# A change to a kernel

A Trainium2 kernel in raw Bass. Each change is traced through the code before it is run; then its result is given, and at the end why.

## The inputs

From the reference program:

~~~python
D_MODEL = 2048
BATCH = 1
SEQ = 128
DEPTH = 1
DEC_BATCH = 1
DEC_SEQ = 256
PAST_LEN = 128
GRID_W = 64
HEAD_DIM = 128
Q_BLOCK = 128
EPS = 1e-6
ROPE_THETA = 10000.0
DA_HEADS = 4
DA_DH = HEAD_DIM // 2
LRU_WIDTH = 512
LRU_BLOCKS = 4
LRU_BS = LRU_WIDTH // LRU_BLOCKS
LRU_C = 8.0
CONV_W = 4
CONV_LEFT = 2
NA_HEADS = 4
NA_ROWS = 8
NA_COLS = 16
GQA_Q_HEADS = 4
GQA_KV_HEADS = 2
IN_SPLITS = (DA_HEADS * HEAD_DIM, DA_HEADS * HEAD_DIM, DA_HEADS * HEAD_DIM,
             LRU_WIDTH, LRU_WIDTH,
             NA_HEADS * HEAD_DIM, NA_HEADS * HEAD_DIM, NA_HEADS * HEAD_DIM,
             GQA_Q_HEADS * HEAD_DIM, GQA_KV_HEADS * HEAD_DIM, GQA_KV_HEADS * HEAD_DIM)
IN_WIDTH = sum(IN_SPLITS)
MIX_WIDTH = DA_HEADS * HEAD_DIM + LRU_WIDTH + NA_HEADS * HEAD_DIM + GQA_Q_HEADS * HEAD_DIM
FFN_HIDDEN = ((8 * D_MODEL // 3 + 255) // 256) * 256
kernel_name = "hybrid_diffusion_parallel_heads_step"
~~~

The reference program's inputs, by name, type and shape:

~~~text
x_prompt: float32 [1, 128, 2048]
x_sample: float32 [1, 256, 2048]
cache_diff_kv: float32 [1, 1, 2, 128, 4, 128]
state_rglru: float32 [1, 1, 2, 512]
cache_na_kv: float32 [1, 1, 2, 128, 4, 128]
cache_gqa_kv: float32 [1, 1, 2, 128, 2, 128]
c: float32 [1, 2048]
c_ctx: float32 [2048]
w_mod: float32 [1, 2048, 12288]
b_mod: float32 [1, 12288]
norm_g: float32 [1, 4, 2048]
w_in: float32 [1, 2048, 5120]
diff_lambda_w: float32 [1, 4, 64]
lru_conv_w: float32 [1, 4, 512]
lru_conv_b: float32 [1, 512]
lru_gate_w: float32 [1, 2, 2, 4, 128, 128]
lru_gate_b: float32 [1, 2, 2, 512]
lru_lambda: float32 [1, 2, 512]
na_rpb: float32 [1, 4, 15, 31]
gqa_qk_g: float32 [1, 2, 128]
w_out: float32 [1, 2048, 2048]
w_ffn_in: float32 [1, 2048, 11264]
w_ffn_out: float32 [1, 5632, 2048]
~~~

## The kernel

This version passes the check below. Parts that the changes do not touch are left out, as marked.

~~~python
from contextlib import ExitStack
import numpy as np
import concourse.bass as bass
from concourse import mybir
F32 = mybir.dt.float32
F32R = mybir.dt.float32r
ALU = mybir.AluOpType
ACT = mybir.ActivationFunctionType
AX_X = mybir.AxisListType.X
P = 128
D = 2048
CTX, LAT = 128, 256
TB = (CTX + LAT) // P
T = CTX + LAT
KD = D // P
NC = 512
KG = 4
HD = 128
IN_W = 5120
IN_N = IN_W // NC
FFN = 5632
FFN_N = FFN // NC
FK = FFN // P
MOD_N = 6 * D // NC
EPS = 1e-6
LAM_INIT = 0.8 - 0.6 * 1.0
GRID_W = 64
BX, DQ, BG, DK, DV, AQ, AK, AV, CQ, CK, CV = 0, 512, 1024, 1536, 1792, 2048, 2560, 3072, 3584, 4096, 4608
IN_BLOCKS = [3, 8, 4, 9, 0, 1, 2, 5, 6, 7]
RAW = 6
RING = 2
HK = KG // 2
KH = KD // 2
KG2 = FK // KG
EARLY = 4
IN_STEPS = IN_N * KG
# ... lines 37 to 43 stand in the diff
    if s < IN_STEPS:
        return ("in",) + in_step(s)
    if s < STEPS:
# ... lines 47 to 65 stand in the diff
N_TILES = len(PLAN)
TILE = {key: t for t, key in enumerate(PLAN)}
GEMM_NO, MOD_NO = {}, {}
# ... lines 69 to 75 stand in the diff
UNITS = [(kind, h, tb) for kind, h in HEADS for tb in range(TB)]
NU = len(UNITS)
A0, C0 = 12, 24
FIRST_GAP = 87
def attention_gaps():
# ... lines 81 to 83 left out
    gaps[base - 2].append((2, "K", 0))
    gaps[base - 1].append((2, "Q", 0))
    for hd, (kind, h) in enumerate(HEADS):
        if kind == "A":
# ... lines 88 to 90 left out
        for tb in range(TB):
            u = TB * hd + tb
            gaps[base + s_at[tb]].append((3, "S", u))
            gaps[base + p_at[tb]].append((1, "P", u))
            gaps[base + v_at[tb]].append((0, "V", u))
        if hd + 1 < len(HEADS):
            if HEADS[hd + 1] not in (("D", 1), ("D", 3)):
                gaps[base + 1].append((2, "K", hd + 1))
# ... lines 99 to 102 left out
    for h in range(4):
        conv[TB * IN_STEPS + h] = ("D", h)
        conv[TB * IN_STEPS + 18 + h] = ("A", h)
# ... lines 106 to 108 left out
for _g in sorted(GAPS):
    for _task in GAPS[_g]:
        if _task[0] in ("P", "K", "Q"):
            T_NO[_task] = len(T_LIST)
            T_LIST.append(_task)
CONV_NO = {_key: _i for _i, (_g, _key) in enumerate(sorted(CONV.items()))}
A_SCALE = {TB * IN_STEPS + 14 + _h: _h for _h in range(4)}
K_SLOT = [0, 0, 1, 1] + [hd % 2 for hd in range(4, 12)]
# ... lines 117 to 119 left out
NA_OFF = 3
NA_RHO = 7
PADW = 48 + 31 + 48
# ... lines 123 to 128 stand in the diff
    RW0 = X0 + TB * D * 4
    HI0 = RW0 + RAW * KG * NC * 4
    H0 = HI0 + RING * KG * NC * 4
    U0 = H0 + 2 * KD * T * 4
    P0 = U0 + FK * T * 4
    def at(name, shape, off, dt=F32):
        return nc.alloc_sbuf_tensor_at(name, shape, dt, offset=base + off)
    x_sb = at("x_sb", [P, TB, D], X0)
    xT = at("xT", [P, KD, T], X0)
# ... lines 138 to 148 left out
    qT = [at(f"qT{s}", [P, T], X0 + 4096 + s * 1536) for s in range(2)]
    pT = at("pT", [P, T], X0 + 7168)
    pb = [at(f"pb{s}", [P, T], X0 + 8704 + s * 1536) for s in range(2)]
    kvA = at("kvA", [P, 2, 512], X0 + 11776)
    kvD = at("kvD", [P, 2, 256], U0 + 55296)
    nabias = at("nabias", [P, 4, 2, 4, GRID_W], U0 + 12288)
    kvC = at("kvC", [P, 2, 512], U0 + 20480)
    rows_st = at("rows_st", [8, P], X0 + 15872)
    raw = at("raw", [P, RAW, KG, NC], RW0)
    whi = at("whi", [P, 2 * RING, HK * NC], HI0, F32R)
    wlo = at("wlo", [P, 2 * RAW, HK * NC], RW0, F32R)
    h_hi = at("h_hi", [P, KD, T], H0, F32R)
    h_lo = at("h_lo", [P, KD, T], H0 + KD * T * 4, F32R)
    j_hi = [at(f"j_hi{s}", [P, KG, T], H0 + s * 12288, F32R) for s in range(2)]
    j_lo = [at(f"j_lo{s}", [P, KG, T], H0 + s * 12288 + 6144, F32R) for s in range(2)]
    y2 = at("y2", [P, TB, D], H0 + KD * T * 4)
    ppad = at("ppad", [GRID_W, 4 * NA_RHO, PADW], H0 + 34816)
    sq = at("sq", [P, KD, T], U0)
    xnT = at("xnT", [P, KD, T], U0 + 12288)
    ysq = at("ysq", [P, 4 * TB, NC], U0 + 12288)
# ... lines 169 to 174 stand in the diff
    rows2 = at("rows2", [P, P], U0 + 57856)
    silu = at("silu", [P, 2, 2, KD], U0 + 58368)
    U = at("U", [P, IN_N, TB, NC], U0)
    pool_t = at("pool_t", [P, 768], U0 + 61440)
    gw = at("gw", [P, 4, P], U0 + 64512)
# ... lines 180 to 185 stand in the diff
    pc2 = at("pc2", [P, P], P0 + 1536)
    modc = at("modc", [P, 96, 2], P0 + 2048)
    stat = at("stat", [P, 2 * KD + 30], P0 + 2816)
    modrow = at("modrow", [P, NC], P0 + 3072)
    diag = at("diag", [P, KG, P], P0 + 3072)
# ... lines 191 to 206 left out
    with ExitStack() as ctx:
        ps = [ctx.enter_context(nc.psum_tensor(f"ps{b}", [P, NC], F32)) for b in range(8)]
        sem = lambda name: ctx.enter_context(nc.semaphore(name))
        raw_in = [sem(f"raw_in{s}") for s in range(RAW)]
        w_hi, w_lo, w_used, m_used = sem("w_hi"), sem("w_lo"), sem("w_used"), sem("m_used")
        par_in, par2_in, x_in, tab_in = sem("par_in"), sem("par2_in"), sem("x_in"), sem("tab_in")
        xp_zero = sem("xp_zero")
        sp_a, sp_e = sem("sp_a"), sem("sp_e")
        par_t, par_cp = sem("par_t"), sem("par_cp")
        silu_t, stat_ok = sem("silu_t"), sem("stat_ok")
        sq_done, rs_done, xn_done = sem("sq_done"), sem("rs_done"), sem("xn_done")
        sq_sum, ms_ps, ms_ok, dg3_ok, rb_ps = sem("sq_sum"), sem("ms_ps"), sem("ms_ok"), sem("dg3_ok"), sem("rb_ps")
        xt_ps = sem("xt_ps")
        h_f, h_hs, h_ls = sem("h_f"), sem("h_hs"), sem("h_ls")
        stat_z, mod_row, mod_tr = sem("stat_z"), sem("mod_row"), sem("mod_tr")
        mod_col, acc_ps, part_a, part_d, u_done, y_done = (sem(n) for n in ("mod_col", "acc_ps", "part_a", "part_d", "u_done", "y_done"))
        l_setup, gw_in = sem("l_setup"), sem("gw_in")
        l_tr, l_xp, l_xc = sem("l_tr"), sem("l_xp"), sem("l_xc")
        l_gate, l_tanh, l_q, l_a, l_tq = sem("l_gate"), sem("l_tanh"), sem("l_q"), sem("l_a"), sem("l_tq")
        l_s, l_mu = sem("l_s"), sem("l_mu")
        l_g1, l_g2, l_gg, l_y = sem("l_g1"), sem("l_g2"), sem("l_gg"), sem("l_y")
        dch, pch = sem("dch"), sem("pch")
        rpb_w, bias_in, bias_ok, nd_sq = sem("rpb_w"), sem("bias_in"), sem("bias_ok"), sem("nd_sq")
        kvd_in, kva_in, kvc_in = sem("kvd_in"), sem("kva_in"), sem("kvc_in")
        lam_p, lam_e, lam_ok = sem("lam_p"), sem("lam_e"), sem("lam_ok")
        rope_ok, mb_hi, mb_lo = sem("rope_ok"), sem("mb_hi"), sem("mb_lo")
        st_t, st_cp = sem("st_t"), sem("st_cp")
        sc_ps, mx, ex, pr = sem("sc_ps"), sem("mx"), sem("ex"), sem("pr")
        t_ps, t_cp, pv_ps, o_ev = sem("t_ps"), sem("t_cp"), sem("pv_ps"), sem("o_ev")
        rc_ok, ss_ok, ra_ok, oa_sc = sem("rc_ok"), sem("ss_ok"), sem("ra_ok"), sem("oa_sc")
        cv_ps, cv_hi, cv_lo = sem("cv_ps"), sem("cv_hi"), sem("cv_lo")
        dg_ok, g_ps, y_part, y_add, y_cp, y_g = (sem(n) for n in ("dg_ok", "g_ps", "y_part", "y_add", "y_cp", "y_g"))
        y_sq, o_ps, x1_ok, x1_in = sem("y_sq"), sem("o_ps"), sem("x1_ok"), sem("x1_in")
        out_st, gate_ok = sem("out_st"), sem("gate_ok")
# ... lines 241 to 246 stand in the diff
            return U[:, col // NC, tb, col % NC:col % NC + w]
        def u3(col, w):
            return U[:, col // NC, :, col % NC:col % NC + w]
# ... lines 250 to 253 left out
        def vblocks(kind, h, tb):
            col = {"A": AV + h * HD, "C": CV + h * HD, "D": DV + h // 2 * HD}[kind]
            if tb == 0:
                return [u1(0, col, HD)]
            hk = h if kind != "D" else h // 2
            cache = {"A": kvA, "C": kvC, "D": kvD}[kind][:, 1, hk * HD:(hk + 1) * HD]
            return [cache, u1(1, col, HD), u1(2, col, HD)]
        def nsoft(kind):
            return 2 if kind == "A" else 1
        KBASE = {"A": 0, "C": 8, "D": 12}
        QCOL = {"A": AQ, "C": CQ, "D": DQ}
# ... lines 265 to 267 left out
        def score_bank(u, j):
            return 4 + j if UNITS[u][0] == "A" else 4 + u % 2
        def probs(u, j):
            return pb[j] if UNITS[u][0] == "A" else pb[u % 2]
        def probs_free(u):
            return T_NO["P", u - 1 if UNITS[u][0] == "A" or u == C0 else u - 2] + 1
        def used(*key):
            return 2 * GEMM_NO[TILE[key]] + 2
# ... lines 276 to 283 left out
        for st in range(STEPS):
            if st < EARLY * KG or st >= IN_STEPS or st % KG == KG - 1:
# ... lines 286 to 289 left out
        def _(sp):
            sp.dma_start(rows1[0:16, :], c.rearrange("a (k p) -> (a k) p", p=P)).then_inc(par_in, 16)
            sp.dma_start(rows1[16:32, :], c_ctx.rearrange("(k p) -> k p", p=P)).then_inc(par_in, 16)
            sp.dma_start(rows1[32:128, :], b_mod.rearrange("a (k p) -> (a k) p", p=P)).then_inc(par_in, 16)
            sp.dma_start(ident[:, :], ident_d).then_inc(par_in, 16)
            for t in range(N_TILES):
# ... lines 296 to 301 stand in the diff
                    i = GATES_AT[PLAN[t]]
                    if i:
                        sp.wait_ge(l_gate, 4 * i)
                    sp.dma_start(gw[:, :, :], gate_w.rearrange("a d g n c e -> (a n) c (d g) e")[i]).then_inc(gw_in, 16)
                sp.dma_start(raw[:, t % RAW].rearrange("p k n -> p (k n)"), wst[t]).then_inc(raw_in[t % RAW], 16)
            for tb in range(TB):
                for b in range(2):
                    part = slice(D // 2 * b, D // 2 * (b + 1))
                    sp.wait_ge(fin, 2 * tb + b + 1)
                    sp.dma_start(y_p[0, :, part] if tb == 0 else y_s[0, (tb - 1) * P:tb * P, part], x_sb[:, tb, part]).then_inc(out_st, 16)
            sp.wait_ge(out_st, 2 * TB * 16)
        @block.scalar
        def _(act):
            def hi(*key):
                t = TILE[key]
                g = GEMM_NO[t]
                act.wait_ge(raw_in[t % RAW], 16 * (t // RAW + 1))
                for b in range(2):
                    if g >= RING:
                        act.wait_ge(w_used, 2 * (g - RING) + b + 1)
                    nc.scalar.activation(whi[:, 2 * (g % RING) + b], raw[:, t % RAW, HK * b:HK * b + HK].rearrange("p k n -> p (k n)"),
# ... lines 323 to 328 left out
            def acc_ready(s, tb):
                if tb < TB - 1:
                    act.wait_ge(acc_ps, 2 * ENDS[s] + tb + 1)
                else:
                    act.wait_ge(w_used, used(*step_key(s)))
# ... lines 334 to 343 left out
            for src in (norm_g.rearrange("a j (k p) -> (a j k) p", p=P),
# ... lines 345 to 349 left out
                act.dma_start(rows2[row:row + src.shape[0], :], src).then_inc(par2_in, 16)
                row += src.shape[0]
            act.wait_ge(par_t, 1)
            nc.scalar.activation(pc1[:, :], ps[4][:, 0:128], ACT.Copy).then_inc(par_cp, 1)
# ... lines 354 to 359 stand in the diff
            nc.scalar.activation(spt[:, 8:16], spt[:, 0:8], ACT.Exp, scale=-1.0).then_inc(sp_e, 1)
            act.wait_ge(x_in, 16)
            for q in range(4):
                nc.scalar.activation(sq[:, KG * q:KG * q + KG, :], xT[:, KG * q:KG * q + KG, :], ACT.Square).then_inc(sq_done, 1)
            def h_high(ks, done, src):
                for k in ks:
                    act.wait_ge(h_f, done + k + 1)
                    nc.scalar.activation(h_hi[:, k, :], src[:, k, :], ACT.Copy).then_inc(h_hs, 1)
# ... lines 368 to 371 left out
            def lru_in(i):
# ... lines 373 to 377 left out
                nc.scalar.activation(XP[:, 2 + L0:2 + L0 + LAT], ps[4][:, CTX:T], ACT.Copy)
                nc.scalar.activation(BGT[:, 0:T], ps[5][:, 0:T], ACT.Copy).then_inc(l_xp, 1)
            def lru_tanh(i):
# ... lines 381 to 383 left out
                nc.scalar.activation(GG[:, 0:T], GT[:, 0:T], ACT.Tanh, scale=0.7978845608028654).then_inc(l_g2, 1)
            def lru_gates(i):
                for g in range(4):
                    d, kind = g % 2, g // 2
                    act.wait_ge(l_gate, i * 4 + g + 1)
                    nc.scalar.activation((RT, II)[kind][d][:, 0:LW], ps[4 + g][:, 0:LW], ACT.Tanh,
                                         bias=hb[:, i + 8 * d + 4 * kind:i + 8 * d + 4 * kind + 1],
                                         scale=0.5).then_inc(l_tanh, 1)
                lru_tanh(i)
                for d in range(2):
                    act.wait_ge(l_q, i * 2 + d + 1)
                    nc.scalar.activation(AA[d][:, 0:LW], RT[d][:, 0:LW], ACT.Exp, scale=-1.0).then_inc(l_a, 1)
                    nc.scalar.activation(TT[d][:, 0:LW], RT[d][:, 0:LW], ACT.Tanh).then_inc(l_tq, 1)
            def lru_sqrt(i):
                for d in range(2):
                    act.wait_ge(l_s, i * 2 + d + 1)
                    nc.scalar.activation(TT[d][:, 0:LW], TT[d][:, 0:LW], ACT.Sqrt, scale=2.0).then_inc(l_mu, 1)
            def norm_squares(heads, col, sl0, done):
                for a in range(TB * heads):
                    if done + a >= 6:
                        act.wait_ge(nd_sq, done + a - 5)
                    nc.scalar.activation(pool_t[:, P * ((done + a) % 6):P * ((done + a) % 6) + P], u1(a // heads, col + a % heads * HD, HD),
                                         ACT.Square, accum_out=nds[:, sl0 + a:sl0 + a + 1]).then_inc(nd_sq, 1)
            def t_out(task):
                kind, what = task
                act.wait_ge(t_ps, T_NO[task] + 1)
                if kind == "P":
# ... lines 411 to 413 left out
                    dst, w = pT[:, 0:w], w
                elif kind == "K":
# ... lines 416 to 419 left out
                    dst, w = kT[K_SLOT[what]][:, :], 4 * P
                else:
                    if what > 1:
                        act.wait_ge(sc_ps, TB * (what - 1))
                    dst, w = qT[what % 2][:, :], T
                nc.scalar.activation(dst, ps[6][:, 0:w], ACT.Copy).then_inc(t_cp, 1)
            def exponent(u):
# ... lines 427 to 432 left out
                for j in range(nsoft(kind)):
                    ins = nc.scalar.activation(probs(u, j)[:, 0:w],
                                               probs(u, j)[:, 0:w] if local else ps[score_bank(u, j)][:, 0:w], ACT.Exp,
                                               bias=negm[:, 2 * (u % 2) + j:2 * (u % 2) + j + 1],
                                               scale=1.0 if local else (0.125 if kind == "A" else HD ** -0.5),
                                               accum_out=psm[:, 2 * (u % 4) + j:2 * (u % 4) + j + 1])
                ins.then_inc(ex, 1)
            def group_out(s, tb):
# ... lines 441 to 455 left out
                elif s >= STEPS - OUT_N:
                    n = s % OUT_N
                    act.wait_ge(y_add, TB * (s - IN_STEPS - OUT_N) + tb + 1)
                    if n == 0 and tb == 0:
                        act.wait_ge(stored, 7 * 16)
                        act.wait_ge(cv_lo, 12)
                    nc.scalar.activation(ysq[:, TB * n + tb, :], y1[n][:, tb, :], ACT.Square,
                                         scale=D ** -0.5, accum_out=yss[:, 4 * tb + n:4 * tb + n + 1]).then_inc(y_sq, 1)
            def gap(s, tb):
# ... lines 465 to 473 left out
                for what, u in GAPS[g]:
                    if what == "V" and UNITS[u][0] == "A":
# ... lines 476 to 479 left out
                        nc.scalar.activation(junk[a % 3][:, :], q_of(u), ACT.Square, accum_out=ssA[:, a:a + 1]).then_inc(ss_ok, 1)
# ... lines 481 to 483 left out
                if g in CONV:
                    kind, h = CONV[g]
                    act.wait_ge(cv_ps, CONV_NO[kind, h] + 1)
                    nc.scalar.activation(h_hi[:, KBASE[kind] + h, :], ps[3][:, 0:T], ACT.Copy).then_inc(cv_hi, 1)
                if s >= STEPS - OUT_N:
                    group_out(s, tb)
            for s in range(STEPS):
                i, phase = (s - EARLY * KG) // 3, (s - EARLY * KG) % 3
                lru = 0 <= i < 4
                m, kgs = mod_tiles(s)
# ... lines 494 to 517 left out
                if s in (IN_STEPS - 2, IN_STEPS - 1):
                    act.wait_ge(w_used, used("in", IN_N - 1, 1))
# ... lines 520 to 525 left out
            def y_out(y, n, last):
                act.wait_ge(w_used, last)
                for tb in range(TB):
                    b = ps[3 * (n % 2) + tb]
                    nc.scalar.activation(y[:, tb, n * NC:(n + 1) * NC], b[:, :], ACT.Copy).then_inc(y_cp, 1)
                    ins = nc.scalar.activation(b[:, :], b[:, :], ACT.Square, scale=D ** -0.5,
                                               accum_out=yss[:, 4 * tb + n:4 * tb + n + 1])
                ins.then_inc(y_done, 1)
            gap(STEPS - 1, 2)
            for tb in range(TB):
                for b in range(2):
                    act.wait_ge(x1_ok, 2 * tb + b + 1)
                    nc.scalar.activation(dump[:, 2 * tb + b, :], x_sb[:, tb, D // 2 * b:D // 2 * (b + 1)], ACT.Square,
                                         scale=D ** -0.5, accum_out=xsh[:, 2 * tb + b:2 * tb + b + 1]).then_inc(sq_done, 1)
            hi("up", 0, 1)
            h_high(range(KD), KD, xnT)
            for f in range(FK):
# ... lines 543 to 548 stand in the diff
            for n in range(4):
                for q in range(KG2):
                    hi("down", n, q)
                    v = n * KG2 + q
# ... lines 553 to 559 stand in the diff
                    if q == 1 and n:
                        y_out(y2, n - 1, used("down", n - 1, KG2 - 1))
            act.wait_ge(w_used, used("down", 3, 1))
            act.wait_ge(g_ps, 16)
            for j in range(2):
                nc.scalar.activation(gate_sb[:, j, :], ps[7 - j][:, :], ACT.Copy).then_inc(gate_ok, 1)
            for tb in range(TB):
                act.wait_ge(o_ps, tb + 1)
                nc.scalar.activation(ysd[:, tb, :], ps[3 + tb][:, :], ACT.Square, scale=D ** -0.5,
                                     accum_out=yss[:, 4 * tb + 3:4 * tb + 4]).then_inc(y_sq, 1)
        @block.tensor
        def _(pe):
            def halves(t):
                g = GEMM_NO[t]
                for b in range(2):
                    pe.wait_ge(w_lo, 2 * g + b + 1)
                    yield b, whi[:, 2 * (g % RING) + b], wlo[:, 2 * (t % RAW) + b]
            def mod_tile(m, kg):
                t = TILE[("mod", m, kg)]
                if kg == 0 and m >= 2:
                    pe.wait_ge(mod_col, m if m >= 8 else m - 1)
                pe.wait_ge(raw_in[t % RAW], 16 * (t // RAW + 1))
# ... lines 582 to 592 left out
            def rows_tile(key, kg, bank, xh, xl, k_last):
                for b, wh, wl in halves(TILE[key]):
# ... lines 595 to 604 left out
                    ins.then_inc(w_used, 1)
# ... lines 606 to 618 left out
            def bank_freed(s, tb):
# ... lines 620 to 632 left out
                elif s <= IN_STEPS + OUT_N:
                    pe.wait_ge(y_part, TB * (s - IN_STEPS - 1) + tb + 1)
                else:
                    pe.wait_ge(y_add, TB * (s - IN_STEPS - OUT_N - 1) + tb + 1)
            def rows_ready(s, k):
                if s < IN_STEPS:
                    pe.wait_ge(h_ls, k + 1)
                elif s < IN_STEPS + OUT_N:
                    pe.wait_ge(mb_lo, k - 3)
                else:
                    pe.wait_ge(cv_lo, {3: 4, 0: 8, 2: 12}[k // KG])
            def step_tile(s, mid, gap):
# ... lines 645 to 647 left out
                first, last = alone or kg == 0, alone or kg == KG - 1
                for tb in range(TB):
# ... lines 650 to 652 left out
                    for b, wh, wl in parts:
# ... lines 654 to 662 left out
                        if tb == TB - 1:
                            ins.then_inc(w_used, 1)
# ... lines 665 to 677 left out
            pe.wait_ge(par_in, 64)
            nc.tensor.transpose(ps[4][:, 0:128], rows1[:, :], ident[:, :]).then_inc(par_t, 1)
            pe.wait_ge(par2_in, 96)
            nc.tensor.transpose(ps[5][:, 0:116], rows2[0:116, :], ident[0:116, 0:116]).then_inc(par_t, 1)
# ... lines 682 to 686 left out
            nc.tensor.matmul(ps[0][:, 0:T], ones[:, :], sq[:, 0, :], start=True, stop=True).then_inc(ms_ps, 1)
# ... lines 688 to 745 left out
            def scores(u):
# ... lines 747 to 753 left out
                for j in range(nsoft(kind)):
                    part = slice(64 * j, 64 * j + 64) if kind == "A" else slice(0, P)
# ... lines 756 to 758 left out
            def p_transposes(u):
# ... lines 760 to 765 left out
                for n in range(width(tb) // P):
                    ins = nc.tensor.transpose(ps[6][:, n * P:(n + 1) * P], probs(u, 0)[:, n * P:(n + 1) * P], ident[:, :])
# ... lines 768 to 776 left out
            def turn_back(kind, h):
                c = CONV_NO[kind, h]
                if c:
                    pe.wait_ge(cv_lo, c)
                if kind == "D":
                    pe.wait_ge(o_ev, TB * (h + 1))
                elif kind == "A":
                    pe.wait_ge(oa_sc, TB * (h + 1))
                else:
# ... lines 786 to 793 stand in the diff
            def gain_bank(idx):
                return (4 + 2 * (idx // 2 % 2) + idx % 2) if idx < 8 else 7 - idx % 2
            def gains(idx):
                pe.wait_ge(dg_ok, idx + 1)
                n = idx // 2
                if idx < 4:
                    pe.wait_ge(ex, NU)
                    pe.wait_ge(o_ev, NU)
                elif idx < 8:
# ... lines 803 to 809 stand in the diff
                    if what == "V":
                        values(n)
                    elif what == "P":
                        p_transposes(n)
                    elif what == "K":
                        keys_turn(n)
                    elif what == "Q":
                        queries_turn(n)
                    else:
# ... lines 819 to 825 stand in the diff
                if g >= TB * (STEPS - OUT_N) and g % TB < 2:
# ... lines 827 to 834 stand in the diff
                i, phase = (s - EARLY * KG + 1) // 3, (s - EARLY * KG + 1) % 3
                if 0 <= i < 4 and phase == 0:
                    lru_turn(i)
# ... lines 838 to 844 left out
            def up(k, bank, w, xs, first, last):
                return nc.tensor.matmul(ps[bank][:, 0:T], w[:, k % KH * P:(k % KH + 1) * P], xs[:, k, :], start=first, stop=last)
            def up_k(k, bank, wh, wl):
                up(k, bank, wh, h_hi, k == 0, False)
                up(k, bank, wh, h_lo, False, False)
                return up(k, bank, wl, h_hi, False, k == KD - 1)
            first = [list(halves(TILE[("up", 0, part)])) for part in range(2)]
            for k in range(KD):
                pe.wait_ge(h_ls, KD + k + 1)
                for part in range(2):
                    b, wh, wl = first[part][k // KH]
                    ins = up_k(k, part, wh, wl)
                    if part == 0 and k % KH == KH - 1:
                        ins.then_inc(w_used, 1)
                if k + 5 < KD:
                    x_transpose(k + 5)
            ins.then_inc(w_used, 2)
            for f in range(1, FK):
                for part in range(2):
                    if f >= 4 and part == 0:
                        pe.wait_ge(h3_ok, f - 3)
                    for b, wh, wl in halves(TILE[("up", f, part)]):
                        for k in range(KH * b, KH * b + KH):
                            ins = up_k(k, 2 * (f % 4) + part, wh, wl)
                        ins.then_inc(w_used, 1)
            for n in range(4):
                if n >= 2:
                    pe.wait_ge(y_done, n - 1)
# ... lines 873 to 880 stand in the diff
                    rows_tile(("down", n, q), q, 3 * (n % 2), j_hi[v % 2], j_lo[v % 2], FK - 1)
                    if q in (4, 8):
                        gains(8 + 2 * n + q // 4 - 1)
        @block.vector
        def _(dve):
            count = [0]
            def link(ins):
                count[0] += 1
                ins.then_inc(dch, 1)
                dve.wait_ge(dch, count[0])
            V = nc.vector
            def lo(*key):
                t = TILE[key]
                g = GEMM_NO[t]
                for b in range(2):
                    dve.wait_ge(w_hi, 2 * g + b + 1)
                    V.tensor_tensor(wlo[:, 2 * (t % RAW) + b], raw[:, t % RAW, HK * b:HK * b + HK].rearrange("p k n -> p (k n)"),
                                    whi[:, 2 * (g % RING) + b].bitcast(F32), ALU.subtract).then_inc(w_lo, 1)
            dve.wait_ge(silu_t, 1)
# ... lines 900 to 905 stand in the diff
            dve.wait_ge(sp_e, 1)
            e8, z8, w8 = spt[:, 8:16], spt[:, 16:24], spt[:, 24:32]
            link(V.tensor_scalar(z8, e8, 2.0, None, ALU.add))
# ... lines 909 to 936 left out
            for q in range(4):
                V.tensor_tensor(xT[:, KG * q:KG * q + KG, :], xT[:, KG * q:KG * q + KG, :],
                                ps[1][:, 0:T].unsqueeze(1).to_broadcast([P, KG, T]), ALU.mult).then_inc(xn_done, 1)
            def mod_out(m):
# ... lines 941 to 944 left out
                V.tensor_tensor(modc[:, k0:k0 + 4, :], modc[:, k0:k0 + 4, :],
                                pc1[:, 32 + k0:36 + k0].unsqueeze(2).to_broadcast([P, 4, 2]), ALU.add).then_inc(mod_col, 1)
            def gain(k0, j, one, ks=range(KD)):
                a, n = ks[0], len(ks)
                g = pc2[:, NG + KD * j + a:NG + KD * j + a + n].unsqueeze(2).to_broadcast([P, n, 2])
                m = modc[:, k0 + a:k0 + a + n, :]
                if one:
                    link(V.scalar_tensor_tensor(m, m, 1.0, g, ALU.add, ALU.mult))
                else:
                    link(V.tensor_tensor(m, m, g, ALU.mult))
            def modulate(k, done, sc, sh):
                if done:
                    dve.wait_ge(xt_ps, k + 1)
                src, dst = (ps[xt_bank(k)], xnT) if done else (xT[:, k], xT)
# ... lines 959 to 962 left out
            def h_low(k, done):
                dve.wait_ge(h_hs, done + k + 1)
                V.tensor_tensor(h_lo[:, k, :], (xnT if done else xT)[:, k, :], h_hi[:, k, :].bitcast(F32), ALU.subtract).then_inc(h_ls, 1)
# ... lines 966 to 971 left out
            def first_h(g):
                dve.wait_ge(mod_col, 2 * g + 2)
# ... lines 974 to 981 left out
            def part_add(s):
                n, kg = in_step(s)
                for tb in range(TB):
                    if tb < TB - 1:
                        dve.wait_ge(acc_ps, 2 * ENDS[s] + tb + 1)
                    else:
                        dve.wait_ge(w_used, used("in", n, kg))
# ... lines 989 to 1003 left out
            def lru_decay(i):
                for d in range(2):
                    dve.wait_ge(l_tanh, i * 4 + d + 1)
                    sp = sp4[:, 4 * d + i:4 * d + i + 1]
                    V.tensor_scalar(RT[d][:, 0:LW], RT[d][:, 0:LW], sp, sp, ALU.mult, ALU.add).then_inc(l_q, 1)
# ... lines 1009 to 1017 left out
            def lru_scan(i):
# ... lines 1019 to 1034 left out
                V.tensor_tensor(U[:, 0, 1:3, i * P:(i + 1) * P], II[0][:, lt].rearrange("p (t f) -> p t f", f=P),
                                GG[:, CTX:T].rearrange("p (t f) -> p t f", f=P), ALU.mult).then_inc(l_y, 1)
            def row_max(u):
# ... lines 1038 to 1040 left out
                scale = 0.125 if kind == "A" else HD ** -0.5
                for j in range(nsoft(kind)):
                    b = ps[score_bank(u, j)]
                    col = 2 * (u % 2) + j
                    src = b[:, 0:w]
                    if kind == "C" and tb > 0:
                        dve.wait_ge(t_ps, probs_free(u))
                        dve.wait_ge(bias_ok, 1)
                        src, scale = probs(u, 0)[:, 0:w], 1.0
# ... lines 1050 to 1074 left out
            def group_add(s, tb):
# ... lines 1076 to 1080 left out
                else:
                    dve.wait_ge(w_used, used(*step_key(s)))
                if j == 1:
                    dve.wait_ge(y_part, TB * n + tb + 1)
                else:
                    dve.wait_ge(y_add, TB * (s - IN_STEPS - 2 * OUT_N) + tb + 1)
                src = y1p if j < 3 else y1
                dst = y1p if j < 2 else y1
                if (j, n, tb) == (2, 3, 0):
                    dve.wait_ge(stored, 7 * 16)
                V.tensor_tensor(dst[n][:, tb, :], src[n][:, tb, :], ps[tb][:, :], ALU.add).then_inc(y_add, 1)
            def gap(s, tb):
# ... lines 1093 to 1108 left out
                        V.tensor_scalar(o, o, rsA[:, a:a + 1], 1.0 - LAM_INIT, ALU.mult, ALU.mult).then_inc(oa_sc, 1)
                if g in CONV:
                    kind, h = CONV[g]
                    dve.wait_ge(cv_hi, CONV_NO[kind, h] + 1)
# ... lines 1113 to 1122 stand in the diff
                for tb in range(TB):
                    dve.wait_ge(y_cp, 3 * n + tb + 1)
                    V.tensor_tensor(y[:, tb, n * NC:(n + 1) * NC], y[:, tb, n * NC:(n + 1) * NC],
                                    ps[7 if tb == 0 else 6][:, :], ALU.mult).then_inc(y_g, 1)
            def y1_gate(n, tb):
                dve.wait_ge(g_ps, 2 * n + (1 if tb == 0 else 2))
                dve.wait_ge(y_sq, TB * n + tb + 1)
                V.tensor_tensor(y1[n][:, tb, :], y1[n][:, tb, :], ps[4 + 2 * (n % 2) + (tb > 0)][:, :], ALU.mult).then_inc(y_g, 1)
            lo("in", *in_step(0))
            for s in range(STEPS):
                i, phase = (s - EARLY * KG) // 3, (s - EARLY * KG) % 3
                lru = 0 <= i < 4
                m, kgs = mod_tiles(s)
# ... lines 1136 to 1141 stand in the diff
                        y1_gate(n - 1, tb)
                if lru and phase == 0:
                    lru_conv(i)
                if KG - 1 in kgs and s < EARLY * KG:
                    mod_out(m)
                if s % 4 == 3 and s < 12:
                    first_h(s // 4 + 1)
                if EARLY <= s < EARLY * KG:
# ... lines 1150 to 1157 stand in the diff
                    lru_decay(i)
                if lru and phase == 2:
                    lru_scan(i)
                if s in (IN_STEPS - 2, IN_STEPS - 1):
                    for b in range(2 * (s % 2), 2 * (s % 2) + 2):
                        dve.wait_ge(mb_hi, b + 1)
                        V.tensor_tensor(h_lo[:, 4 + b, :].rearrange("p (t f) -> p t f", f=P), u3(BX + b * P, P),
# ... lines 1165 to 1174 stand in the diff
                    diagonal(G_M, n + 1, 1, 2 * n + 2)
            dve.wait_ge(x1_in, 32)
            def residual(tb):
# ... lines 1178 to 1185 left out
            def norm_diagonal(tb):
                dve.wait_ge(rs_done, 5 + tb)
                if tb == 0:
                    dve.wait_ge(g_ps, 8)
                V.tensor_scalar(diag[:, tb, :], ident[:, :], xrs[:, tb:tb + 1], None, ALU.mult).then_inc(xn_done, 1)
# ... lines 1191 to 1193 left out
            norm_diagonal(0)
            residual(2)
            norm_diagonal(1)
# ... lines 1197 to 1202 stand in the diff
                dve.wait_ge(s_tanh, f + 1)
# ... lines 1204 to 1219 stand in the diff
                        diagonal(G_F, n, 1 if q == 3 else 0, 8 + 2 * n + (q == 6))
            dve.wait_ge(gate_ok, 2)
            dve.wait_ge(y_g, 21)
            for tb in range(TB):
# ... lines 1224 to 1227 left out
                for b in range(2):
                    c = slice(D // 2 * b, D // 2 * (b + 1))
# ... lines 1230 to 1232 left out
        def _(pool):
            G = nc.gpsimd
            count = [0]
            def link(ins):
                count[0] += 1
                ins.then_inc(pch, 1)
                pool.wait_ge(pch, count[0])
            G.memset(ones[:, :], 1.0)
# ... lines 1241 to 1244 left out
            G.memset(stat[:, 2 * KD:], 0.0).then_inc(stat_z, 1)
            link(G.memset(ppad[:, :, :], 0.0))
            for h in range(4):
                src = bass.AP(tensor=na_rpb.tensor, offset=(h * 15 + 4) * 31, ap=[[0, GRID_W], [31, NA_RHO], [1, 31]])
# ... lines 1249 to 1254 stand in the diff
            G.memset(XP[:, :], 0.0).then_inc(xp_zero, 1)
            pool.dma_start(tables[:, :], tables_d).then_inc(tab_in, 16)
            pool.dma_start(gbc[:, :, :].rearrange("p j d -> p (j d)"),
                           bass.AP(tensor=qk_g.tensor, offset=0, ap=[[0, P], [1, 2 * HD]])).then_inc(tab_in, 16)
            pool.dma_start(lamw[:, :, :].rearrange("p j d -> p (j d)"),
                           bass.AP(tensor=lam_w.tensor, offset=0, ap=[[0, P], [1, 256]])).then_inc(tab_in, 16)
# ... lines 1261 to 1300 left out
            def store(dst, src):
                pool.dma_start(dst, src).then_inc(stored, 16)
                stores[0] += 16
            for n in range(4):
# ... lines 1305 to 1307 left out
                G.tensor_tensor(GT[:, 0:T], GT[:, 0:T], BGT[:, 0:T], ALU.mult).then_inc(l_g1, 1)
                pool.wait_ge(l_g2, n + 1)
                link(G.tensor_scalar(GG[:, 0:T], GG[:, 0:T], 1.0, 0.5, ALU.add, ALU.mult))
                G.tensor_tensor(GG[:, 0:T], GG[:, 0:T], BGT[:, 0:T], ALU.mult).then_inc(l_gg, 1)
# ... lines 1312 to 1338 left out
            for h in range(4):
                for r in range(4):
                    src = bass.AP(tensor=rpb_pad.tensor, offset=(h * NA_RHO + NA_OFF - r) * PADW + GRID_W - 1,
                                  ap=[[4 * NA_RHO * PADW - 1, GRID_W], [PADW, 4], [1, GRID_W]])
                    pool.dma_start(nabias[r % 2 * GRID_W:(r % 2 + 1) * GRID_W, h, r // 2], src).then_inc(bias_in, 16)
            pool.wait_ge(bias_in, 256)
            nb = nabias[:, :, :, :, :].rearrange("p h q i w -> p (h q i) w")
            G.tensor_tensor(nb, nb, tables[:, 0:64].unsqueeze(1).to_broadcast([P, 32, GRID_W]), ALU.add).then_inc(bias_ok, 1)
# ... lines 1347 to 1373 left out
            for tb in range(TB):
                r = xrs[:, tb:tb + 1]
                pool.wait_ge(sq_done, 4 + 2 * tb + 1)
                link(G.tensor_scalar(r, xsh[:, 2 * tb:2 * tb + 1], 1.0, EPS, ALU.mult, ALU.add))
# ... lines 1378 to 1383 stand in the diff
                pool.wait_ge(y_sq, 12 + tb + 1)
                row_scale(tb)
            pool.wait_ge(stored, stores[0])
# ... lines 1387 to 1389 left out
_OUTS = [(1, CTX, D), (1, LAT, D), (1, 1, 2, CTX, 4, HD), (1, 1, 2, 512), (1, 1, 2, CTX, 4, HD), (1, 1, 2, CTX, 2, HD)]
def weight_tiles(w_mod, w_in, w_out, w_ffn_in, w_ffn_out):
# ... lines 1392 to 1394 left out
    def chunk(w, n):
        return w[:, P * n:P * (n + 1)].reshape(KD, P, P).transpose(1, 0, 2).reshape(P, KD * P)
    out = np.empty((N_TILES, P, KG * NC), w_mod.dtype)
# ... lines 1398 to 1403 stand in the diff
            out[t] = rows(w_out, a, b)
        elif kind == "up":
            out[t] = chunk(w_ffn_in, FK + a if b == 0 else a)
# ... lines 1407 to 1409 left out
def shape_tables():
# ... lines 1411 to 1416 left out
    for half in (16, 32):
# ... lines 1418 to 1420 left out
        for f in (np.cos, np.sin):
            v = f(ang.astype(np.float32)).astype(np.float32).reshape(2, P, m)
            parts.append(v.transpose(1, 0, 2).reshape(P, 2 * m))
# ... lines 1424 to 1441 left out
~~~

## The check

Each version is built for the chip and then run in the instruction-level simulator with its race detector on. The run must end, and the outputs must be finite and agree with the reference within bounds. A version can fail by a data race, a semaphore race, a deadlock, NaN or inf, wrong values, a read of memory that it has not written, or a refusal by the build. The simulator fills memory that was never written with NaN and refuses most reads of bytes that still belong to an earlier tile. The race detector takes semaphore waits and drains, with what follows from them, as order. Queue order serves between TensorE's matmuls and transposes, except in the row-tile case below; on another engine it does not order a compute instruction's write after an earlier compute instruction's read, whatever the distance. It also counts as data races, when nothing orders them, two engines on one PSUM bank and 32-partition quadrant, reads included; two matmuls from different row tiles of one tiling mode into one bank and quadrant; and two Pool instructions in which different Q7 cores both read or both write the same 16 partitions, the cores being counted from each operand's start partition. A wait on an engine's compute instruction covers its earlier compute instructions. Most reads of SBUF or PSUM bytes last written under another tensor's name are refused, padding included.

## Change 1, to the kernel above

~~~diff
--- before.py
+++ after.py
@@ -37,7 +37,8 @@
 OUT_N = D // NC
 OUT_KG = [1, 3, 0, 2]
 STEPS = IN_STEPS + OUT_N * KG
-MOD_ORDER = [4, 0, 5, 1, 6, 2, 7, 3] + list(range(8, 24))
+MOD_ORDER = [4, 0, 5, 1, 6, 2, 7, 3] + list(range(8, 20))
+GATE_F = 4
 def in_step(s):
     return (s % EARLY, s // EARLY) if s < EARLY * KG else (s // KG, s % KG)
 def step_key(s):
@@ -47,19 +48,19 @@
         return ("out", s % OUT_N, OUT_KG[(s - IN_STEPS) // OUT_N])
     return ("up", 0, 0)
 def mod_tiles(s):
-    if s < IN_STEPS:
-        m, first = 2 + s // 2, s % 2 * 2
-        return m, [] if s == 0 else [0, 1, 2, 3] if s == 1 else [first, first + 1]
-    if s - IN_STEPS in (2, 3, 4, 5):
-        m, first = 22 + (s - IN_STEPS - 2) // 2, s % 2 * 2
-        return m, [first, first + 1]
-    return 0, []
+    m, first = 2 + s // 2, s % 2 * 2
+    if s == 0 or m >= len(MOD_ORDER):
+        return 0, []
+    return m, [0, 1, 2, 3] if s == 1 else [first, first + 1]
 def tile_plan():
     plan = [("mod", m, kg) for m in range(2) for kg in range(KG)]
     for s in range(STEPS):
         m, kgs = mod_tiles(s)
         plan += [("mod", m, kg) for kg in kgs] + [step_key(s)]
-    plan += [("up", f, part) for f in range(FK) for part in range(2)]
+    for f in range(FK):
+        plan += [("up", f, part) for part in range(2)]
+        if GATE_F <= f < GATE_F + KD:
+            plan.append(("gate", f - GATE_F, 0))
     plan += [("down", n, q) for n in range(D // NC) for q in range(KG2)]
     return plan
 PLAN = tile_plan()
@@ -69,7 +70,7 @@
 for _t, _key in enumerate(PLAN):
     if _key[0] == "mod":
         MOD_NO[_t] = len(MOD_NO)
-    else:
+    elif _key[0] != "gate":
         GEMM_NO[_t] = len(GEMM_NO)
 SH_M, SC_M, G_M, SH_F, SC_F, G_F = (KD * j for j in range(6))
 HEADS = [("D", h) for h in range(4)] + [("A", h) for h in range(4)] + [("C", h) for h in range(4)]
@@ -123,6 +124,7 @@
 def build(nc, wst, xt_d, x_p, x_s, cdiff, state, cna, cgqa, c, c_ctx, b_mod, norm_g, lam_w, conv_w,
           conv_b, gate_w, gate_b, lru_lam, na_rpb, qk_g, ident_d, tables_d,
           y_p, y_s, o_diff, o_state, o_na, o_gqa):
+    silu_d = nc.dram_tensor("silu_rows", (2 * KD, P), F32, kind="Internal").ap()
     rpb_pad = nc.dram_tensor("rpb_pad", (GRID_W, 4 * NA_RHO * PADW), F32, kind="Internal").ap()
     base = (nc.sbuf_base + 31) // 32 * 32
     X0 = 0
@@ -169,6 +171,7 @@
     dump = at("dump", [P, 2 * TB, D // 2], H0)
     ysd = at("ysd", [P, TB, NC], U0)
     gate_sb = at("gate_sb", [P, 2, NC], U0 + 8192)
+    diag_b = at("diag_b", [P, KG, P], U0 + 43008)
     dg3 = at("dg3", [P, TB, P], U0 + 2 * TB * D * 4)
     dsel = at("dsel", [P, TB, P], U0 + 2 * TB * D * 4 + 1536)
     rows1 = at("rows1", [P, P], U0 + 57344)
@@ -180,6 +183,9 @@
     y1 = [at(f"y1_{n}", [P, TB, NC], off) for n, off in enumerate((U0, U0 + 61440, U0 + 6144, U0 + 36864))]
     y1p = y1[0:3] + [at("y1p_3", [P, TB, NC], X0 + 16384)]
     h3T = at("h3T", [P, FK, T], U0)
+    srow = at("srow", [2 * KD, P], U0 + 58880)
+    sbc = at("sbc", [P, 2, D], U0 + 51200)
+    product = at("product", [P, D], U0 + 43008)
     ident = at("ident", [P, P], P0)
     ones = at("ones", [P, P], P0 + 512)
     pc1 = at("pc1", [P, P], P0 + 1024)
@@ -241,6 +247,7 @@
         s_tanh, s_silu, h3_ok = sem("s_tanh"), sem("s_silu"), sem("h3_ok")
         jh, jl = sem("jh"), sem("jl")
         fin = sem("fin")
+        srow_t, srow_ok, srow_w, sbc_in, dot_ok = (sem(n) for n in ("srow_t", "srow_ok", "srow_w", "sbc_in", "dot_ok"))
         stored = sem("stored")
         block = ctx.enter_context(nc.Block())
         def u1(tb, col, w):
@@ -296,6 +303,8 @@
                 if t >= RAW:
                     if t - RAW in GEMM_NO:
                         sp.wait_ge(w_used, 2 * GEMM_NO[t - RAW] + 2)
+                    elif PLAN[t - RAW][0] == "gate":
+                        sp.wait_ge(dot_ok, 2 * PLAN[t - RAW][1] + 2)
                     else:
                         sp.wait_ge(m_used, MOD_NO[t - RAW] + 1)
                 if PLAN[t] in GATES_AT:
@@ -354,6 +363,8 @@
             act.wait_ge(par_cp, 1)
             nc.scalar.activation(silu[:, 0].rearrange("p j k -> p (j k)"), pc1[:, 0:32], ACT.Tanh,
                                  scale=0.5).then_inc(silu_t, 1)
+            act.wait_ge(par_in, 64)
+            nc.scalar.activation(srow[:, :], rows1[0:2 * KD, :], ACT.Tanh, scale=0.5).then_inc(srow_t, 1)
             act.wait_ge(par_t, 2)
             nc.scalar.activation(pc2[:, 0:116], ps[5][:, 0:116], ACT.Copy).then_inc(par_cp, 1)
             act.wait_ge(sp_a, 1)
@@ -543,6 +554,8 @@
                 if f + 1 < FK:
                     hi("up", f + 1, 0)
                 act.wait_ge(w_used, used("up", f, 0))
+                if f == 28:
+                    act.wait_ge(dot_ok, 2 * KD)
                 nc.scalar.activation(h3T[:, f, :], ps[2 * (f % 4)][:, 0:T], ACT.Tanh, scale=0.5).then_inc(s_tanh, 1)
                 if f + 1 < FK:
                     hi("up", f + 1, 1)
@@ -553,7 +566,7 @@
                     if n == 0:
                         act.wait_ge(h3_ok, KG * q + KG)
                     if v < 2:
-                        act.wait_ge(w_used, used("up", FK - 1, 1))
+                        act.wait_ge(w_used, used("up", FK - 1, 1) - 1 + v)
                     else:
                         act.wait_ge(w_used, used("down", (v - 2) // KG2, (v - 2) % KG2))
                     nc.scalar.activation(j_hi[v % 2][:, :, :], h3T[:, KG * q:KG * q + KG, :], ACT.Copy).then_inc(jh, 1)
@@ -786,8 +799,6 @@
                     pe.wait_ge(o_ev, C0 + TB * (h + 1))
                 if (kind, h) == ("D", 0):
                     pe.wait_ge(st_cp, 1)
-                if (kind, h) == ("A", 0):
-                    pe.wait_ge(mod_col, 24)
                 for tb in range(TB):
                     ins = nc.tensor.transpose(ps[3][:, tb * P:(tb + 1) * P], u1(tb, QCOL[kind] + h * HD, HD), ident[:, :])
                 ins.then_inc(cv_ps, 1)
@@ -803,7 +814,8 @@
                     pe.wait_ge(y_g, 3 * (n - 1))
                 else:
                     pe.wait_ge(y_g, 3 * n)
-                nc.tensor.matmul(ps[gain_bank(idx)][:, :], ones[:, :], diag[:, :, :].rearrange("p f n -> p (f n)"),
+                src = diag_b if idx < 8 and idx % 2 else diag
+                nc.tensor.matmul(ps[gain_bank(idx)][:, :], ones[:, :], src[:, :, :].rearrange("p f n -> p (f n)"),
                                  start=True, stop=True).then_inc(g_ps, 1)
             def gap(g):
                 for what, n in GAPS[g]:
@@ -819,7 +831,7 @@
                         scores(n)
                 if g == TB * IN_STEPS - 1:
                     pe.wait_ge(l_y, 4)
-                    pe.wait_ge(mod_col, 22)
+                    pe.wait_ge(mod_col, 20)
                     nc.tensor.transpose(ps[3][0:8, 0:P], stc[:, :], ident[:, :]).then_inc(st_t, 1)
                 if g in CONV:
                     turn_back(*CONV[g])
@@ -827,8 +839,6 @@
                     gains(2 * (g // TB - STEPS + OUT_N) + g % TB)
             for s in range(STEPS):
                 m, kgs = mod_tiles(s)
-                if m >= 22 and kgs and kgs[0] == 0:
-                    pe.wait_ge(cv_lo, 4)
                 for kg in kgs:
                     mod_tile(m, kg)
                 step_tile(s, m if KG - 1 in kgs else None, gap)
@@ -873,8 +883,8 @@
                 for q in range(KG2):
                     v = n * KG2 + q
                     pe.wait_ge(jl, v + 1)
-                    if v == 0:
-                        pe.wait_ge(h3_ok, FK)
+                    if v < 2:
+                        pe.wait_ge(h3_ok, FK - 2 + 2 * v)
                     if v == 4 * KG2 - 1:
                         last_tile(("down", n, q), q, 3 * (n % 2), j_hi[v % 2], j_lo[v % 2], FK - 1)
                         break
@@ -900,6 +910,9 @@
             link(V.scalar_tensor_tensor(silu[:, 1].rearrange("p j k -> p (j k)"), silu[:, 0].rearrange("p j k -> p (j k)"),
                                         1.0, pc1[:, 0:32], ALU.add, ALU.mult))
             V.tensor_scalar(stat[:, 0:2 * KD].rearrange("p (k j) -> p j k", j=2), silu[:, 1], 0.5, None, ALU.mult).then_inc(stat_ok, 1)
+            dve.wait_ge(srow_t, 1)
+            link(V.scalar_tensor_tensor(srow[:, :], srow[:, :], 1.0, rows1[0:2 * KD, :], ALU.add, ALU.mult))
+            V.tensor_scalar(srow[:, :], srow[:, :], 0.5, None, ALU.mult).then_inc(srow_ok, 1)
             dve.wait_ge(par_cp, 2)
             V.tensor_scalar(hb[:, :], pc2[:, GB:GB + 16], 0.5, None, ALU.mult).then_inc(l_setup, 1)
             V.scalar_tensor_tensor(spt[:, 0:8], pc2[:, LL:LL + 8], -1.0, pc2[:, LL:LL + 8], ALU.mult, ALU.max).then_inc(sp_a, 1)
@@ -1113,10 +1126,13 @@
                     k = KBASE[kind] + h
                     V.tensor_tensor(h_lo[:, k, :], ps[3][:, 0:T], h_hi[:, k, :].bitcast(F32), ALU.subtract).then_inc(cv_lo, 1)
             def diagonal(g0, n, cond, idx):
-                if idx:
+                if idx >= 8:
                     dve.wait_ge(g_ps, idx)
+                elif idx >= 2:
+                    dve.wait_ge(g_ps, idx - 1)
+                dst = diag_b if idx < 8 and idx % 2 else diag
                 for f in range(4):
-                    ins = V.tensor_scalar(diag[:, f, :], ident[:, :], modc[:, g0 + 4 * n + f, cond:cond + 1], None, ALU.mult)
+                    ins = V.tensor_scalar(dst[:, f, :], ident[:, :], modc[:, g0 + 4 * n + f, cond:cond + 1], None, ALU.mult)
                 ins.then_inc(dg_ok, 1)
             def y_gate(y, n, idx):
                 dve.wait_ge(g_ps, idx + 2)
@@ -1136,6 +1152,8 @@
                 n = s - (STEPS - OUT_N)
                 if s > EARLY * KG:
                     gap(s - 1, 2)
+                if n >= 0:
+                    diagonal(G_M, n, 0, 2 * n + 1)
                 lo(*step_key(s + 1))
                 if n > 0:
                     for tb in range(TB):
@@ -1150,8 +1168,6 @@
                     part_add(s)
                 if s >= EARLY * KG:
                     gap(s, 0)
-                    if n >= 0:
-                        diagonal(G_M, n, 0, 2 * n + 1)
                     if KG - 1 in kgs:
                         mod_out(m)
                 if lru and phase == 1:
@@ -1165,10 +1181,9 @@
                                         h_hi[:, 4 + b, :].rearrange("p (t f) -> p t f", f=P).bitcast(F32),
                                         ALU.subtract).then_inc(mb_lo, 1)
                 if s == IN_STEPS + 7:
-                    dve.wait_ge(mod_col, 24)
+                    dve.wait_ge(mod_col, 20)
                     gain(G_M, 1, False)
                     gain(SC_F, 2, True)
-                    gain(G_F, 3, False)
                 if s >= EARLY * KG:
                     gap(s, 1)
                 if -1 <= n < OUT_N - 1:
@@ -1197,6 +1212,22 @@
             norm_diagonal(2)
             lo("up", 0, 1)
             mod_and_split(range(KD), KD, SC_F, SH_F)
+            def j_low(v):
+                q = v % KG2
+                dve.wait_ge(jh, v + 1)
+                V.tensor_tensor(j_lo[v % 2][:, :, :], h3T[:, KG * q:KG * q + KG, :], j_hi[v % 2][:, :, :].bitcast(F32),
+                                ALU.subtract).then_inc(jl, 1)
+            def gate_dots(j):
+                t = TILE[("gate", j, 0)]
+                w = raw[:, t % RAW].rearrange("p k n -> p (k n)")
+                if j == 0:
+                    dve.wait_ge(sbc_in, 16)
+                else:
+                    dve.wait_ge(dot_ok, 2 * j)
+                dve.wait_ge(raw_in[t % RAW], 16 * (t // RAW + 1))
+                for c, dst in ((0, product[:, :]), (1, w)):
+                    V.scalar_tensor_tensor(dst, w, 1.0, sbc[:, c, :], ALU.mult, ALU.mult,
+                                           accum_out=modc[:, G_F + j, c:c + 1]).then_inc(dot_ok, 1)
             for f in range(FK):
                 if f + 1 < FK:
                     lo("up", f + 1, 0)
@@ -1204,16 +1235,25 @@
                 V.scalar_tensor_tensor(h3T[:, f, :], h3T[:, f, :], 1.0, ps[2 * (f % 4)][:, 0:T], ALU.add, ALU.mult).then_inc(s_silu, 1)
                 if f + 1 < FK:
                     lo("up", f + 1, 1)
+                if f == FK - 1:
+                    lo("down", 0, 0)
+                    j_low(0)
                 dve.wait_ge(w_used, used("up", f, 1))
                 dve.wait_ge(s_silu, f + 1)
                 V.scalar_tensor_tensor(h3T[:, f, :], h3T[:, f, :], 0.5, ps[2 * (f % 4) + 1][:, 0:T], ALU.mult, ALU.mult).then_inc(h3_ok, 1)
+                if GATE_F <= f < GATE_F + KD:
+                    gate_dots(f - GATE_F)
+                if f == GATE_F + KD:
+                    dve.wait_ge(dot_ok, 2 * KD)
+                    link(V.tensor_tensor(modc[:, G_F:G_F + KD, :], modc[:, G_F:G_F + KD, :],
+                                         pc1[:, 32 + G_F:32 + G_F + KD].unsqueeze(2).to_broadcast([P, KD, 2]), ALU.add))
+                    gain(G_F, 3, False)
             for n in range(4):
                 for q in range(KG2):
                     v = n * KG2 + q
-                    lo("down", n, q)
-                    dve.wait_ge(jh, v + 1)
-                    V.tensor_tensor(j_lo[v % 2][:, :, :], h3T[:, KG * q:KG * q + KG, :], j_hi[v % 2][:, :, :].bitcast(F32),
-                                    ALU.subtract).then_inc(jl, 1)
+                    if v:
+                        lo("down", n, q)
+                        j_low(v)
                     if q == 1 and n:
                         y_gate(y2, n - 1, 8 + 2 * (n - 1))
                     if q in (3, 6):
@@ -1249,6 +1289,8 @@
                 pool.dma_start(ppad[:, NA_RHO * h:NA_RHO * (h + 1), 48:79], src).then_inc(rpb_w, 16)
             pool.wait_ge(rpb_w, 64)
             pool.dma_start(rpb_pad, ppad[:, :, :].rearrange("p r w -> p (r w)")).then_inc(rpb_w, 16)
+            pool.wait_ge(srow_ok, 1)
+            pool.dma_start(silu_d, srow[:, :]).then_inc(srow_w, 16)
             pool.wait_ge(ms_ok, 1)
             inv_rms(xrs[:, :], xss[:, :], 3, D).then_inc(rs_done, 1)
             pool.wait_ge(h_ls, KD)
@@ -1378,6 +1420,10 @@
                 pool.wait_ge(sq_done, 4 + 2 * tb + 2)
                 link(G.tensor_tensor(r, r, xsh[:, 2 * tb + 1:2 * tb + 2], ALU.add))
                 G.tensor_tensor(r, r, negh[:, 0:1], ALU.pow).then_inc(rs_done, 1)
+            pool.wait_ge(srow_w, 16)
+            pool.wait_ge(h_ls, 2 * KD)
+            pool.dma_start(sbc[:, :, :].rearrange("p j k -> p (j k)"),
+                           bass.AP(tensor=silu_d.tensor, offset=0, ap=[[0, P], [1, 2 * D]])).then_inc(sbc_in, 16)
             pool.wait_ge(rs_done, 7)
             row_means(y_done, 3)
             for tb in range(TB):
@@ -1398,6 +1444,8 @@
     for t, (kind, a, b) in enumerate(PLAN):
         if kind == "mod":
             out[t] = rows(w_mod, MOD_ORDER[a], b)
+        elif kind == "gate":
+            out[t] = w_mod[:, P * (G_F + a):P * (G_F + a + 1)].T
         elif kind == "in":
             out[t] = rows(w_in, IN_BLOCKS[a], b)
         elif kind == "out":
~~~

### Trace

1. Hunks in order:
   - `MOD_ORDER` is cut to 20 entries and `GATE_F=4` is added.
   - `mod_tiles` returns tiles only for m<20. `tile_plan` adds 16 gate tiles after up f=4..19, and these get no `GEMM_NO`.
   - `silu_d` is added in DRAM.
   - New SBUF names are `diag_b` U0+43008 (2048 B), `srow` U0+58880 (512 B, 32 partitions), `sbc` U0+51200 (16384 B) and `product` U0+43008 (8192 B).
   - New semaphores are `srow_t`, `srow_ok`, `srow_w`, `sbc_in` and `dot_ok`.
   - SP: slot release by `dot_ok`.
   - ACT: `srow` tanh, a `dot_ok` wait at f=28, and a changed wait for j_hi at v<2.
   - PE: two waits removed, `diag_b` for odd gains, `mod_col` 20, `h3_ok` 42/44 at v<2.
   - DVE: srow finish, earlier odd diagonals, `gate_dots`, early `j_low(0)`, and the G_F gain moved to f=20.
   - Pool: two DMAs. Host: gate tiles.

2. Mod tiles. With m=2+s//2 and s=0 empty, s=1 gives all four tiles of m=2, and s=35 gives m=19. Twenty `mod_out` calls give `mod_col`=20, so the waits for 20 are met. Entries 8..19 reach modc column 79, so G_M (32..47) and SC_F (64..79) are filled before s=47. The removed waits served m=22 and 23, which no longer exist.

3. Gate values. The host tile is `w_mod[:, cols].T`, [128, 2048], matching KG*NC. `sbc` flattens the 32 rows of `silu_d`: c first, then c_ctx, the order of `silu` and `pc1`. `accum_out` fills modc[:, 80+j, c]. At f=20 the wait for 32, a linked bias add and `gain` follow. The numbers agree.

4. Ring slots. With gate tile t in place, up(f+1,1) is t+2 and needs t-4 = up(f-1,1), released by PE. A gate slot is released at `dot_ok` 2j+2. DVE reaches those dots without needing a tile behind them beyond t+2, so no cycle shows.

5. In `gate_dots`, does the c=1 write over `w` race with the c=0 read? No wait stands between them. ACT's `y_out` in the passing kernel reads `b` and then squares `b` in place, likewise with no wait. That shows the shape is tolerated where the writer itself reads the same bytes, but it is not a general rule; some risk stays. Product reuse is covered by `dot_ok, 2 * j`.

6. `diag_b` covers U[:,7,0], the CQ columns holding C outputs. Its first write is at s=52. DVE has already run gap(51,2). PE step 52 needs `cv_lo` 12, so every C turn-back lies at g ≤ 155, and the last `cv_hi` wait precedes the write. `stored, 7*16` was also waited at group (2,3,0), s=51. For reuse, idx=3 waits `g_ps` 2, idx=4 waits 3, idx=7 waits 6. gains(5) needs `y_g` 3 from y1_gate(0) at s=53. This is sound and free of a cycle.

7. `sbc` spans 51200..67584, including `y1[1]` at 61440. Pool waits `h_ls, 2 * KD`, and DVE's later h_low calls follow its residual reads of y1. ACT's reads were waited through `y_sq`. The end, 67584, equals FK*T*4, so it fits. h3T f=28 starts at 43008, and ACT waits `dot_ok` 32 before writing it; DVE's write follows `s_tanh`. Closed.

8. Down start. j_hi[0] with j_lo[0] covers 12288 B, k 0..7 of h_hi, and those are free after the first half of up(43,1): used-1. j_hi[1] waits the second half. PE v=0 writes banks 0..2; f=40 and 41 used banks 0..3, and `h3_ok` 42 covers them. DVE's early `j_low(0)` needs `jh` 1, whose waits are `h3_ok` 4 and PE's first half. No deadlock.

9. `srow` life. ACT writes it after par_in 64, DVE finishes it with a link, and `srow_ok` gates the pool DMA. All 32 rows are written and the name stays the same. The last access is the DMA read `pool.dma_start(silu_d, srow[:, :]).then_inc(srow_w, 16)`.

10. Who next writes 58880..59392? U has 6144 B per block: block 9 starts at 55296, and its tb=1 part covers 57344..59392, so `srow` is inside it on partitions 0..31. Block 9 (CV) is accumulated at steps 36..39 and written by ACT. Is that write ordered after the DMA read? The only wait on `srow_w` is `pool.wait_ge(srow_w, 16)`, just before the `sbc` load, far past step 39. The diff shows every use of this new semaphore, so no omitted line can wait on it.

11. Could another edge close step 10? Pool goes on to `ms_ok` and `h_ls` without waiting for the DMA; its later signals cover issue, not completion. Later Pool DMAs such as `tables` do signal `tab_in`. The Trainium skill's DMA page says two DMAs through the same engine are not ordered and only the full completion semaphore shows that data has landed. A detector that took queue order among DMAs would hide this, and that remains the doubt. `rows1`, `rows2` and `silu` in the same block are read by engines, whose completion later semaphores carry; `srow` is read by a DMA.

12. Weighing. Gates, ring, banks and h3T reuse close. The unclosed access is the block 9 write over `srow` against its DMA read: in practice thousands of nanoseconds apart, so values would be right, but no wait orders them. The in-place dot is a weaker second suspicion. The forecast is a data race at U block 9, with a pass possible if some queue order counts.

Verdict before the run: it fails with a data race (chance of passing: 42 in 100).

### Result

The version passed the check. It also gave the right result on a Trainium2 chip.

## Why change 1 passed

A near version deadlocked:

~~~text
DeadlockException: Deadlock detected!
simulate(): machine quiescent with 43 timeline(s) still parked — deadlock:
  core 0 I-14200: parked on SemWait { wait: SyncWait { sync_type: semaphore, id: 211, ant_name: Some("sbc_in"), wait_mode: sem_ge_imm, wait_value: Some(16), wait_reg: None }, receive_overhead_ns: 11 }
  core 0 I-15401: parked on SemWait { wait: SyncWait { sync_type: semaphore, id: 141, ant_name: Some("y_done"), wait_mode: sem_ge_imm, wait_value: Some(3), wait_reg: None }, receive_overhead_ns: 35 }
[cut]
~~~

From that version to this one:

~~~diff
--- before.py
+++ after.py
@@ -1421,4 +1421,8 @@
                 link(G.tensor_tensor(r, r, xsh[:, 2 * tb + 1:2 * tb + 2], ALU.add))
                 G.tensor_tensor(r, r, negh[:, 0:1], ALU.pow).then_inc(rs_done, 1)
+            pool.wait_ge(srow_w, 16)
+            pool.wait_ge(h_ls, 2 * KD)
+            pool.dma_start(sbc[:, :, :].rearrange("p j k -> p (j k)"),
+                           bass.AP(tensor=silu_d.tensor, offset=0, ap=[[0, P], [1, 2 * D]])).then_inc(sbc_in, 16)
             pool.wait_ge(rs_done, 7)
             row_means(y_done, 3)
~~~

The easiest break is liveness. `gate_dots(0)` runs on DVE in the `up` loop at f=4 and stops at `dve.wait_ge(sbc_in, 16)`. Only the Pool load of `sbc` raises `sbc_in`. It stands before `row_means(y_done, 3)`, and its own wait, `pool.wait_ge(h_ls, 2 * KD)`, is met by `mod_and_split(range(KD), KD, SC_F, SH_F)`, which DVE runs before the loop. Nothing the load needs lies behind the dots, while `y_done` comes only from the down phase, behind them.

The near version lacks exactly these lines, so nothing in it raises `sbc_in`. Its message shows I-14200 parked on `sbc_in` for 16 and I-15401 on `y_done` for 3, likely DVE's first dot and Pool's `row_means`. The message shows that a wait needs a producer; that the producer must not depend on the wait follows from the code alone.

The same `h_ls` wait keeps the load, 51200 to 67584, off `y1[1]` at 61440 until `xnT` has been built. No run shows the load without that wait, or placed after `row_means`.

The run also reported no race on `srow`, whose reader is an earlier Pool DMA. Which order the detector credited is not shown.

The trace in hindsight. Steps 11 and 12 went wrong. Step 10's facts hold: the only wait on `srow_w` comes far past step 39. Step 11 looked for another edge but cited just the write side of the DMA rule and held that Pool's later signals cover issue only, and step 12 concluded from it that "no wait orders them". The access to `srow` is a DMA read. The Trainium skill's DMA page says that, within one queue of one SDMA engine, a later completion guarantees that an earlier descriptor has finished reading, though not writing, and that on the Pool path all 16 engines post the increment. Later Pool DMAs such as `pool.dma_start(tables[:, :], tables_d).then_inc(tab_in, 16)` can therefore carry the read's end to whoever waits on them. Which edge applied is not printed.

Step 5's suspicion, the in-place second dot, did not fail either; its comparison with `y_out` held. Step 7 tested the bytes of `sbc` but no step tested whether `sbc_in` could arrive before `y_done`, the place the near version broke.

To carry over. When a late load feeds one engine's loop, check that its issuing engine reaches it before any wait that depends on that loop. When a DMA only reads a buffer that is reused later, look also for full completion waits on later DMAs of the same Pool queue, since those cover earlier reads.
